# A change to a kernel

A Trainium2 kernel in raw Bass. Each change is traced through the code before it is run; then its result is given, and at the end why.

## The inputs

From the reference program:

~~~python
D_MODEL = 1024
BATCH = 1
SEQ = 128
DEPTH = 4
DEC_BATCH = 1
DEC_SEQ = 256
PAST_LEN = 128
GRID_W = 64
N_MIXERS = 3
N_POOL_LAYERS = (DEPTH + 2) // 3
N_MLSTM_LAYERS = (DEPTH + 1) // 3
N_MLA_LAYERS = DEPTH // 3
NORM_EPS = 1e-6
POOL_WINDOWS = (2, 4, 8, 16)
POOL_GROUPS = 4
POOL_GW = D_MODEL // POOL_GROUPS
MLSTM_HEADS = 4
MLSTM_DV = D_MODEL // MLSTM_HEADS
MLSTM_DK = MLSTM_DV // 2
MLSTM_CHUNK = 64
MLSTM_IN = 2 * MLSTM_HEADS * MLSTM_DK + 2 * MLSTM_HEADS * MLSTM_DV + 4 * MLSTM_HEADS
MLA_HEADS = 8
MLA_NOPE = 128
MLA_ROPE = 64
MLA_V = 128
MLA_Q_LORA = 512
MLA_KV_LORA = 256
MLA_IN = MLA_Q_LORA + MLA_KV_LORA + MLA_ROPE
ATTN_SCALE = (MLA_NOPE + MLA_ROPE) ** -0.5
ROPE_BASE = 10000.0
Q_BLOCK = 128
N_EXPERTS = 16
N_EXPERT_GROUPS = 4
EXPERTS_PER_GROUP = N_EXPERTS // N_EXPERT_GROUPS
TOP_K = 2
D_EXPERT = 256
kernel_name = "hybrid_pool_mlstm_mla_moe_diffusion_step"
~~~

The reference program's inputs, by name, type and shape:

~~~text
x_prompt: float32 [1, 128, 1024]
x_sample: float32 [1, 256, 1024]
state_mlstm_C: float32 [1, 1, 2, 4, 128, 256]
state_mlstm_n: float32 [1, 1, 2, 4, 128]
state_mlstm_m: float32 [1, 1, 2, 4]
cache_mla_ckv: float32 [1, 1, 128, 256]
cache_mla_kpe: float32 [1, 1, 128, 64]
c: float32 [1, 1024]
c_ctx: float32 [1024]
w_ada: float32 [4, 1024, 6144]
b_ada: float32 [4, 6144]
norm_mix: float32 [4, 1024]
norm_ffn: float32 [4, 1024]
norm_final: float32 [1024]
w_pool: float32 [2, 4, 256, 256]
pool_scale: float32 [2, 1024]
w_mlstm_in: float32 [1, 1024, 3088]
b_mlstm_gate: float32 [1, 4, 4]
mlstm_head_g: float32 [1, 1024]
w_mlstm_out: float32 [1, 1024, 1024]
w_mla_in: float32 [1, 1024, 832]
mla_q_g: float32 [1, 512]
mla_kv_g: float32 [1, 256]
w_mla_qb: float32 [1, 512, 1536]
w_mla_kvb: float32 [1, 256, 2048]
w_mla_out: float32 [1, 1024, 1024]
w_router: float32 [1024, 16]
b_router: float32 [16]
w_exp_gate: float32 [4, 16, 1024, 256]
w_exp_up: float32 [4, 16, 1024, 256]
w_exp_down: float32 [4, 16, 256, 1024]
~~~

## The kernel

This version passes the check below. Parts that the changes do not touch are left out, as marked.

~~~python
from contextlib import ExitStack
import numpy as np
import concourse.bass as bass
from concourse import mybir
F32 = mybir.dt.float32
U32 = mybir.dt.uint32
ALU = mybir.AluOpType
ACT = mybir.ActivationFunctionType
AX = mybir.AxisListType
P = 128
D = 1024
KC = D // P
CTX, LAT = 128, 256
TOK = CTX + LAT
NT = TOK // P
# ... lines 16 to 22 left out
MH, DK, DV = 4, 128, 256
# ... lines 24 to 46 left out
def constants():
    s = np.arange(P)
    ident = np.eye(P, dtype=np.float32)
# ... lines 50 to 53 left out
    for g, w in enumerate(WINDOWS):
# ... lines 55 to 60 left out
        band[:, g] = np.concatenate([full[i * P:(i + 1) * P, a:b] for i, (a, b) in enumerate(BAND)], 1)
# ... lines 62 to 80 left out
    return {"k_tri": tri, "k_base": base, "k_ident": ident, "k_mask": mask, "k_band": band, "k_trig": trig, "k_rot": rot, "k_sel": sel}
def build(nc, A, O, Xg, Yg):
    ctx = ExitStack()
    with ctx:
# ... lines 85 to 88 left out
        ps = [ctx.enter_context(nc.psum_tensor(f"bank{i}", [P, 512], F32)) for i in range(8)]
        xT = sb("xT", [P, KC, TOK])
        hT = sb("hT", [P, KC, TOK])
        scratch = sb("scratch", [P, KC * TOK])
        ring = sb("ring", [P, RING, UNIT])
        ident = sb("ident", [P, P])
# ... lines 95 to 120 left out
        rows = ctx.enter_context(nc.sbuf_tensor("sb_rows", [P, COLS], U32))
# ... lines 122 to 128 left out
        sq = scratch[:, :].rearrange("p (k t) -> p k t", k=KC)
        def view(off, *dims):
            n = int(np.prod(dims))
            assert off + n <= 14816, (off, dims)
            v = arena[:, off:off + n]
            if len(dims) == 2:
                v = v.rearrange("p (a b) -> p a b", a=dims[0])
            elif len(dims) == 3:
                v = v.rearrange("p (a b c) -> p a b c", a=dims[0], b=dims[1])
            elif len(dims) == 4:
                v = v.rearrange("p (a b c d) -> p a b c d", a=dims[0], b=dims[1], c=dims[2])
            return v
# ... lines 141 to 169 left out
        og = scratch[:, 0:NT * D].rearrange("p (t h d) -> p t h d", t=NT, h=MH)
        lg = scratch[:, 0:TOK]
# ... lines 172 to 174 left out
        rE = rB
        rA = grow[0:MH, 4:6, :]
        rS = grow[0:MH, 6:8, :]
# ... lines 178 to 184 left out
        qnT = scratch[:, 0:AH * TOK].rearrange("p (h t) -> p h t", h=AH)
# ... lines 186 to 200 left out
        aside = [[scratch[:, 0:1024], scratch[:, 1024:2048]], [scratch[:, 2048:3072], view(2048, 1024)],
# ... lines 202 to 222 left out
        wF = scratch[:, 0:UNIT]
# ... lines 224 to 234 left out
        gate_full = sem("gate_full"); gate_tok = sem("gate_tok"); turns_full = sem("turns_full")
        rows_done = sem("rows_done"); rowc_ready = sem("rowc_ready")
# ... lines 237 to 244 left out
        out_c = sem("out_c"); out_m = sem("out_m"); l_ready = sem("l_ready")
# ... lines 246 to 255 left out
        mask_ready = sem("mask_ready"); pos_full = sem("pos_full"); slots_ready = sem("slots_ready")
        paced = sem("paced"); acc_set = sem("acc_set"); acc_mixed = sem("acc_mixed"); tokens_out = sem("tokens_out")
        xg_in = [sem(f"xg_in{i}") for i in range(2)]; xt_full2 = sem("xgT_full"); xa_ready = sem("xa_ready"); xb_ready = sem("xb_ready")
        gu_full = sem("gu_full"); sil_ready = sem("sil_ready"); hid_ready = sem("hid_ready"); hidT_full = sem("hidT_full")
        hidT_ready = sem("hidT_ready"); yp_full = sem("yp_full"); ya_ready = sem("ya_ready"); yb_ready = sem("yb_ready")
        y_stored = [sem(f"y_stored{i}") for i in range(2)]; yg_in = [sem(f"yg_in{i}") for i in range(NT)]
        yw_ready = sem("yw_ready"); ys_ready = sem("ys_ready"); yc_full = sem("yc_full")
        f_comb = sem("f_comb"); f_combT = sem("f_combT"); f_combT_ready = sem("f_combT_ready"); f_rows = sem("f_rows")
        f_w = sem("f_w"); f_gu = sem("f_gu"); f_cb = sem("f_cb"); f_sg = sem("f_sg"); f_hid = sem("f_hid")
        f_y = sem("f_y"); f_yused = sem("f_yused"); f_zero = sem("f_zero"); f_step = sem("f_step"); experts_set = sem("experts_set"); side_in = sem("side_in"); spill_done = sem("spill_done")
# ... lines 266 to 275 stand in the diff
        mixed_done = {}
        n_mixed = 0
        for g in MIXED:
            for k in range(KC):
                n_mixed += len(ACC[g][1]) + (len(ACC[g][0]) if k else 0)
                mixed_done[g, k] = n_mixed
        units = []
        def slot(u):
            return ring[:, u % RING, :]
        def add(src, cols, release):
            units.append((src, cols, release))
        def ada_units(*groups):
            for g in groups:
                L, cols = g // 3, slice((g % 3) * UNIT, (g % 3 + 1) * UNIT)
                for k in range(KC):
                    add((A["w_ada"][L, k * P:(k + 1) * P, cols], 1, UNIT), UNIT, (ada_unit, KC * g + k + 1))
        def mixed_units(g, *rows):
            for k in rows:
                mixed_unit[g, k] = len(units)
                add((A["w_ada"][g // 3, k * P:(k + 1) * P, (g % 3) * UNIT:(g % 3 + 1) * UNIT], 1, UNIT), UNIT,
                    (acc_mixed, mixed_done[g, max(k, 1)]))
        n_y = 0
# ... lines 298 to 304 stand in the diff
        for L in range(LAYERS):
            kind, j = L % 3, L // 3
            if kind == 0:
                add((A["w_pool"][j].rearrange("g c d -> (g c) d"), KC, 256), 2048, (z_full, 12 * (j + 1)))
                if L == 0:
                    ada_units(1, 2)
            elif kind == 1:
                w = A["w_mlstm_in"][j]
                for i in range(4):
                    add((w[:, i * 256:(i + 1) * 256], KC, 256), 2048, (qk_full, 2 * (i + 1)))
                    if i:
                        mixed_units(4, *((0, 1), (2, 3), (4, 5))[i - 1])
                for i in range(4):
# ... lines 318 to 325 stand in the diff
                    add((A["w_mlstm_out"][j][:, i * 256:(i + 1) * 256], KC, 256), 2048, (y_full, n_y + 2 * (i + 1)))
            else:
                w = A["w_mla_in"][j]
                for i in range(3):
                    add((w[:, i * 256:(i + 1) * 256], KC, 256), 2048, (pl_full, NT * (i + 1)))
                    mixed_units(9, *((0, 1), (2, 3, 4), (5, 6, 7))[i])
                for i in range(4):
                    add((A["w_mla_qb"][j][:, i * 384:(i + 1) * 384], QL // P, 384), 1536, (qp_full, i + 1))
                    mixed_units(10, 2 * i, 2 * i + 1)
                for i in range(2):
                    add((A["w_mla_kvb"][j][:, i * 1024:(i + 1) * 1024], KVL // P, 1024), 2048, (vt_full, 4 * (i + 1)))
                for i in range(4):
                    mixed_units(11, 2 * i, 2 * i + 1)
# ... lines 339 to 396 left out
        def _(sp):
            def load(u):
                src, n, _ = units[u]
                ap, k, c = src[0:3]
# ... lines 401 to 405 left out
                if len(src) == 3:
                    ap = ap.rearrange("(k p) n -> p k n", p=P)
                elif src[4] < FIXED:
                    ap = ap[src[3], src[4]].rearrange("(p k) n -> p k n", p=P)
                else:
                    L, p = src[3:5]
# ... lines 412 to 418 left out
            def load_side(L):
                e = expert(L, ASIDE)
                for n, name in enumerate(("w_exp_gate", "w_exp_up", "w_exp_down")):
# ... lines 422 to 428 left out
                    else:
                        sp.dma_start(scratch[:, 0:UNIT] if n == 0 else view(0, UNIT), w).then_inc(side_in, 16)
            chosen = {}
            for t in range(NT):
                src = A["x_prompt"][0] if t == 0 else A["x_sample"][0, (t - 1) * P:t * P]
                sp.dma_start(x_in[:, t, :], src).then_inc(x_loaded, 16)
# ... lines 435 to 445 left out
        def _(pe):
# ... lines 447 to 457 left out
            def ada(g, *rows):
                for k in rows:
                    if k == 0 and g:
                        pe.wait_ge(mrow_ready, g)
                        pe.wait_ge(mod_added, g)
                    w = take()
                    for q in range(4):
                        ins = mm(ps[7][32 * q:32 * q + 2, :], cond[:, k, :], w[:, q * 512:(q + 1) * 512], k == 0, k == KC - 1)
                    ins.then_inc(ada_unit, 1)
            def ada_sum(g):
                pe.wait_ge(mrow_ready, g)
                pe.wait_ge(mod_added, g)
                pe.wait_ge(acc_mixed, mixed_done[g, KC - 1])
                for c in range(2):
                    for q in range(4):
                        ap, a = [(ap, a) for ap, a, b in ACC[g][c] if a <= q * 512 < b][0]
                        ins = mm(ps[7][32 * q:32 * q + 2, :], order[:, 4 - c:6 - c], ap[:, q * 512 - a:(q + 1) * 512 - a],
                                 c == 0, c == 1)
                ins.then_inc(ada_unit, KC)
            def ada_columns(g):
                pe.wait_ge(mrow_ready, g + 1)
                for j in range(4):
                    ins = pe.transpose(ps[7][:, j * P:(j + 1) * P], mrow[:, j * P:(j + 1) * P], ident[:, :])
                ins.then_inc(ada_full, 1)
# ... lines 482 to 510 left out
            def norm_routed(L, n):
# ... lines 512 to 515 left out
                for g in ADA_OUTPUT[L]:
                    ada_sum(g)
# ... lines 518 to 526 left out
            def project(r, src, ready, n_src):
                for i in range(4):
                    w = take().rearrange("p (k n) -> p k n", k=KC)
                    for b in range(2):
# ... lines 531 to 533 left out
                        for k in range(KC):
                            if c == 0:
                                pe.wait_ge(ready, n_src[k])
                            ins = mm(ps[c % 4][:, 0:TOK], w[:, k, b * P:(b + 1) * P], src(k), k == 0, k == KC - 1)
# ... lines 538 to 571 left out
            def pool_mixer(r):
# ... lines 573 to 576 left out
                if r == 0:
                    ada(1, 0, 1, 2, 3)
                    project_group(r, 0, w)
                    project_group(r, 1, w)
                    ada(1, 4, 5)
                    project_group(r, 2, w)
                    project_group(r, 3, w)
                    ada(1, 6, 7)
                    ada_columns(1)
# ... lines 586 to 596 left out
            def mlstm(r):
# ... lines 598 to 605 left out
                for g in range(4):
                    for t in range(NT):
                        ins = pe.transpose(ps[g][0:MH, t * P:(t + 1) * P], g_tok[:, t, g * 4:(g + 1) * 4], ident[:, :])
                ins.then_inc(turns_full, 1)
                for i in range(4):
                    w = take().rearrange("p (k n) -> p k n", k=KC) if i else w_first
                    for b in range(2):
                        c = 2 * i + b
                        if c == 0:
                            continue
                        if c >= 2:
                            pe.wait_ge(qk_ready, c - 1)
# ... lines 618 to 623 stand in the diff
                        c = NT * i + t
                        if c >= 2:
                            pe.wait_ge(v_ready, c - 1)
                        else:
                            pe.wait_ge(qk_ready, 7 + c)
# ... lines 629 to 642 stand in the diff
                        c = NT * i + t
                        pe.wait_ge(*((l_ready, c - 1) if c >= 2 else (v_ready, 11 + c)))
# ... lines 645 to 658 stand in the diff
                    state["item"] = n + 1
                    if n >= 3:
                        pe.wait_ge(*head_items[n - 3])
                    return ps[4 + n % 3]
                def scores_of(h):
                    for c, (a, t) in enumerate(((0, 0), (1, 1), (2, 2), (1, 2))):
                        mm(ps[0][:, c * P:(c + 1) * P], kT[:, h, a * P:(a + 1) * P], qT[:, h, t * P:(t + 1) * P], True, True)
                    mm(ps[1][:, 0:P], kT[:, h, 2 * P:3 * P], qT[:, h, P:2 * P], True, True)
                    pe.transpose(ps[1][:, P:2 * P], kT[:, h, 0:P], ident[:, :]).then_inc(s_full, 1)
                def maxima_of(h):
                    for d in range(2):
                        if h:
                            pe.wait_ge(w_ready, 2 * (h - 1) + d + 1)
                            pe.wait_ge(sw_ready, 2 * (h - 1) + d + 1)
                        mm(ps[2 + d][:, 0:TOK], sel[:, h, :], rM[:, d, :], True, True).then_inc(mbc_full, 1)
# ... lines 674 to 683 left out
                    if t:
                        pe.wait_ge(q_ready, 2 * h + d + 1)
                        ins = mm(b, qs[:, d, (t - 1) * P:t * P], cx[:, d, h, :], False, True)
                    ins.then_inc(p_full, 1)
                def turn_head(h):
                    pe.wait_ge(hn_ready, NT * (h + 1))
                    for b in range(2):
                        out = bank()
                        for t in range(NT):
                            ins = pe.transpose(out[:, t * P:(t + 1) * P], hs[:, t, h, b * P:(b + 1) * P], ident[:, :])
# ... lines 694 to 730 stand in the diff
                    if i < 3:
                        w = take().rearrange("p (k n) -> p k n", k=KC)
                    else:
                        w = w_kp
                    n = 256 if i < 3 else ROPE
                    for t in range(NT):
                        c = NT * i + t
                        if c >= 4:
                            pe.wait_ge(pl_ready, c - 3)
                        for k in range(KC):
# ... lines 741 to 745 left out
                for c in range(4):
                    pe.wait_ge(pl_ready, 9 + c)
                    for t in range(NT):
                        ins = pe.transpose(ps[c][:, t * P:(t + 1) * P], pl[:, t, c * P:(c + 1) * P], ident[:, :])
# ... lines 750 to 752 left out
                for c in range(2):
                    for s in range(4):
                        src = cache[:, c * P:(c + 1) * P] if s == 1 else \
                            pl[:, max(s - 1, 0), QL + c * P:QL + (c + 1) * P]
                        ins = pe.transpose(ps[4 + c][:, s * P:(s + 1) * P], src, ident[:, :])
                    ins.then_inc(ck_full, 1)
                pe.wait_ge(kp_ready, 1)
                for s in range(4):
                    ins = pe.transpose(ps[6][:, s * P:(s + 1) * P], kp2[:, s, :], ident[:, :])
# ... lines 762 to 771 left out
                for i in range(4):
# ... lines 773 to 790 left out
                    if i == 1:
                        rotate(0, kpT[:, KEYS - LAT:KEYS])
                        ada_sum(9)
                ada_columns(9)
# ... lines 795 to 822 left out
                ada_sum(10)
# ... lines 824 to 842 left out
                for c in range(NT * AH):
                    h, t = c // NT, c % NT
                    pe.wait_ge(p_ready, c + 1)
                    if t == 0:
                        if h >= 2:
                            pe.wait_ge(oT_ready, h - 1)
                        ins = pe.transpose(ps[5 + h % 2][:, 384:512], pr[:, c % 3, 0:P], ident[:, :])
                    else:
                        if t == 1 and h:
                            pe.wait_ge(pt_ready, 3 * h)
                        for s in range(3):
                            bank, o = (ps[3], s * 256) if s < 2 else (ps[4], 0)
                            ins = pe.transpose(bank[:, o + (t - 1) * P:o + t * P], pr[:, c % 3, s * P:(s + 1) * P], ident[:, :])
# ... lines 856 to 860 left out
                    if c == 1:
                        ada_columns(10)
                output(AH - 1)
                project(r, lambda k: hT[:, k, :], oT_ready, [k + 1 for k in range(KC)])
            def experts(L, n):
# ... lines 866 to 876 left out
                for c in (range(2 * NT) if L == 0 else TURNS):
# ... lines 878 to 884 left out
                    for k in range(4):
                        ins = pe.transpose(ps[c][:, k * P:(k + 1) * P],
                                           hT[:, 4 * (c % 2) + k, (c // 2) * P:(c // 2 + 1) * P], ident[:, :])
                    ins.then_inc(ht_full, 1)
                for g in ADA_WINDOW[L]:
                    ada(g, 4, 5)
                if L == 0:
                    count_picks()
                for g in ADA_WINDOW[L]:
                    ada(g, 6)
# ... lines 895 to 909 left out
                for g in ADA_WINDOW[L]:
                    ada(g, 7)
# ... lines 912 to 926 left out
                def tokens(o):
                    pe.wait_ge(xg_in[(o - 1) % 2], 16 * (HALF[(o - 1) % 2] * L + (o - 1) // 2 + 1))
                    for c in range(2):
                        for k in range(4):
                            ins = pe.transpose(ps[2 + c][:, k * P:(k + 1) * P], xg[:, (o - 1) % 2, (4 * c + k) * P:(4 * c + k + 1) * P],
                                               ident[:, :])
# ... lines 933 to 943 left out
                def turn_hidden(o):
                    pe.wait_ge(hid_ready, R + o + 1)
                    for f in range(2):
                        ins = pe.transpose(ps[4][:, f * P:(f + 1) * P], hid[:, f * P:(f + 1) * P], ident[:, :])
# ... lines 948 to 959 left out
                def turn_last():
                    pe.wait_ge(slots_ready, 6 * L + 5)
                    for t in range(NT):
                        ins = pe.transpose(ps[7][:, t * P:(t + 1) * P], last_pick[:, t, :], ident[:, :])
                    ins.then_inc(yc_full, 1)
                def combine():
# ... lines 966 to 972 left out
                    for c in range(KC):
                        for t in range(NT):
                            if c == 0 or c == 4 and t == NT - 1:
                                pe.wait_ge(ys_ready, 5 * L + t + 2 + c // 4)
                            ins = pe.matmul(bank[c][:, t * P:(t + 1) * P], yrow[t][0][:, c * P:(c + 1) * P], ident[:, :],
# ... lines 978 to 980 left out
                for g in ADA_WINDOW[L] + ADA_OUTPUT[L]:
                    ada_columns(g)
# ... lines 983 to 1004 left out
                with pe.If(over > 0):
                    pe.wait_ge(f_comb, L + 1)
                    pe.wait_ge(x_ready, 8 * (n + 2))
                    for t in range(NT):
                        ins = pe.transpose(ps[4][0:NE, t * P:(t + 1) * P], rt[:, 11, t * NE:(t + 1) * NE], ident[:, :])
# ... lines 1010 to 1041 left out
            pe.transpose(ps[6][:, 0:124], rows_in[0:124, 0, :], ident[0:124, 0:124])
            pe.transpose(ps[6][:, 128:224], rows_in[0:96, 1, :], ident[0:96, 0:96])
            pe.transpose(ps[6][:, 256:352], rows_in[0:96, 2, :], ident[0:96, 0:96]).then_inc(vec_t, 1)
            pe.wait_ge(x_loaded, 16 * NT)
            for c in range(KC):
                if c >= 4:
                    pe.wait_ge(x_ready, c - 3)
                for t in range(NT):
                    ins = pe.transpose(ps[c % 4][:, t * P:(t + 1) * P], x_in[:, t, c * P:(c + 1) * P], ident[:, :])
# ... lines 1051 to 1053 left out
            ada(0, *range(KC))
            ada_columns(0)
            for L in range(LAYERS):
# ... lines 1057 to 1061 left out
                if L == 0:
                    pe.wait_ge(const_in, 16 * NCONST)
                    ada(2, 0, 1, 2, 3, 4, 5)
                if L:
                    norm_routed(L, 2 * L + 1)
                else:
                    norm(1)
                    ada(2, 6, 7)
                    ada_columns(2)
                for g in ADA_WINDOW[L]:
                    ada(g, 0, 1, 2, 3)
                experts(L, 2 * L + 1)
            def final():
# ... lines 1075 to 1079 left out
                def turn(k):
                    for t in range(NT):
                        out, x = turned_x[t][k // 4][:, (k % 4) * P:(k % 4 + 1) * P], xT[:, k, t * P:(t + 1) * P]
                        if k < 4:
                            ins = pe.transpose(out, x, ident[:, :])
# ... lines 1085 to 1108 left out
        def _(act):
# ... lines 1110 to 1115 left out
            act.dma_start(ident[:, :], A["k_ident"]).then_inc(ident_in, 16)
# ... lines 1117 to 1131 left out
            def mod_rows(g):
                act.wait_ge(ada_unit, 8 * (g + 1))
                if g:
                    act.wait_ge(ada_full, g)
                act.activation(mrow[:, :], ps[7][:, :], ACT.Copy).then_inc(mrow_ready, 1)
            def mixed_first(g):
                i = MIXED.index(g)
                arrived(act, mixed_unit[g, 0])
                for ap, a, b in ACC[g][0]:
                    ins = act.activation(ap, slot(mixed_unit[g, 0])[:, a:b], ACT.Copy, scale=cond[:, 0, 0:1])
                ins.then_inc(acc_set, 1)
# ... lines 1143 to 1177 left out
            def mlstm(r):
                act.wait_ge(turns_full, 1)
                for d in range(2):
                    step(act.activation(rB[:, d, :], ps[2 * d + 1][0:MH, 0:TOK], ACT.Abs))
                settle()
                step(act.activation(rB, rB, ACT.Exp, scale=-1.0))
                settle()
                act.activation(rI, rB, ACT.Ln, bias=1.0).then_inc(softplus, 1)
                mixed_first(4)
                for c in range(8):
                    act.wait_ge(qk_full, c + 1)
                    dst = (qT if c < 4 else kT)[:, c % 4, :]
                    act.activation(dst, ps[5 + c % 2][:, 0:TOK], ACT.Copy, scale=float(DK ** -0.5) if c < 4 else 1.0).then_inc(qk_ready, 1)
# ... lines 1191 to 1204 stand in the diff
                act.wait_ge(rowc_ready, 1)
                def weights_of(h):
                    for d in range(2):
                        act.wait_ge(mm_ready, 2 * h + d + 1)
                        for a in range(NT):
                            act.activation(wgt[:, d, a * P:(a + 1) * P], wgt[:, d, a * P:(a + 1) * P], ACT.Exp, scale=-1.0,
                                           bias=rowc[:, d, 0, a, h:h + 1])
                        a, t = (1, 2) if d == 0 else (2, 1)
                        act.activation(wgt[:, d, 3 * P:4 * P], ps[2 + d][:, t * P:(t + 1) * P], ACT.Exp, scale=-1.0,
                                       bias=rowc[:, d, 0, a, h:h + 1]).then_inc(w_ready, 1)
# ... lines 1215 to 1218 left out
                        act.activation(qs[:, d, :], ps[2 + d][:, CTX:TOK], ACT.Exp, scale=-1.0,
                                       bias=m0_all[:, MH * d + h:MH * d + h + 1]).then_inc(sw_ready, 1)
                def turned_head(h):
                    for b in range(2):
                        c = 2 * h + b
                        act.wait_ge(hsT_full, c + 1)
                        n = head_items.index((hsT_ready, c + 1))
                        act.activation((qT if b == 0 else kT)[:, h, :], ps[4 + n % 3][:, 0:TOK], ACT.Copy,
                                       scale=vecs[:, 104 + c:105 + c]).then_inc(hsT_ready, 1)
                act.wait_ge(o_ready, 12)
# ... lines 1229 to 1237 stand in the diff
                            act.wait_ge(out_m, 32)
                        if h and c == NT:
# ... lines 1240 to 1247 stand in the diff
                        turned_head(h - 1)
                    act.wait_ge(ss_ready, NT * (h + 1))
                    for t in range(NT):
                        step(act.activation(ndb[:, t, 0:DV], hs[:, t, h, 0:DV], ACT.Square, accum_out=ssq[:, NT * h + t:NT * h + t + 1]))
                    settle()
                    ms, lo = ssq[:, NT * h:NT * (h + 1)], hrs[:, NT * h:NT * (h + 1)]
                    step(act.activation(lo, ms, ACT.Ln, scale=1.0 / DV, bias=eps[:, 0:1]))
                    settle()
                    step(act.activation(lo, lo, ACT.Copy, scale=-0.5))
                    settle()
                    for t in range(NT):
# ... lines 1259 to 1265 stand in the diff
                for c in range(12):
                    i, t = c // 3, c % 3
                    act.wait_ge(pl_full, c + 1)
                    n = 256 if i < 3 else ROPE
                    act.activation(pl[:, t, i * 256:i * 256 + n], ps[c % 4][:, 0:n], ACT.Copy).then_inc(pl_ready, 1)
                    if i in (1, 2):
                        o, n, g = (0, QL, 0) if i == 1 else (QL, KVL, 3)
                        act.wait_ge(pl_ready, c + 1)
                        step(act.activation(vt_early[:, 0:n], pl[:, t, o:o + n], ACT.Square, accum_out=acol[:, g + t:g + t + 1]))
                        settle()
# ... lines 1276 to 1285 left out
                mixed_first(10)
                nq = 0
                for i in range(4):
# ... lines 1289 to 1293 left out
                    if i == 2:
                        mod_rows(9)
# ... lines 1296 to 1300 left out
                mod_rows(10)
# ... lines 1302 to 1318 left out
                mixed_first(11)
            def experts(L, n):
                def turned_rows(half):
                    for i, c in enumerate(TURNS if L else range(2 * NT)):
# ... lines 1323 to 1361 left out
                for g in ADA_WINDOW[L] + ADA_OUTPUT[L]:
                    mod_rows(g)
# ... lines 1364 to 1390 left out
            mod_rows(0)
            for L in range(LAYERS):
# ... lines 1393 to 1397 left out
                if L == 0:
                    mod_rows(1)
# ... lines 1400 to 1404 left out
                if L == 0:
                    mod_rows(2)
# ... lines 1407 to 1414 left out
        def _(v):
# ... lines 1416 to 1423 left out
            step(v.tensor_reduce(fold[:, :], ident[:, :].rearrange("p (q x) -> p x q", q=4)[:, 0:32, :], AX.X, ALU.add))
# ... lines 1425 to 1437 left out
            def mod_columns(n):
                L, g = n // 3, n % 3
                v.wait_ge(ada_full, n + 1)
                cols = ps[7][:, :].rearrange("p (j q c) -> p q j c", j=4, q=4)[:, :, :, 0:2]
                v.tensor_tensor(mod[:, L, 16 * g:16 * (g + 1), :].rearrange("p (q j) c -> p q j c", q=4), cols,
                                b_ada[:, 48 * L + 16 * g:48 * L + 16 * (g + 1)].rearrange("p (q j) -> p q j", q=4)
                                .unsqueeze(3).to_broadcast([P, 4, 4, 2]), ALU.add).then_inc(mod_added, 1)
                v.wait_ge(mod_added, n + 1)
                if g == 1 and L % 3 == 0:
                    j = L // 3
                    step(v.tensor_tensor(gpool[:, j, :, :], mod[:, L, 16:24, :],
                                         vecs[:, 88 + 8 * j:96 + 8 * j].unsqueeze(2).to_broadcast([P, KC, 2]), ALU.mult))
                elif g != 1:
                    a, m, o = (0, 8, 16) if g == 0 else (1, 32, 48)
                    gain = vecs[:, o + 8 * L:o + 8 * L + 8].unsqueeze(2).to_broadcast([P, KC, 2])
                    step(v.scalar_tensor_tensor(out=amp[:, L, a, :, :], in0=mod[:, L, m:m + 8, :], scalar=1.0, in1=gain,
                                                op0=ALU.add, op1=ALU.mult))
                settle()
            def mix(g, *rows):
                i = MIXED.index(g)
                for k in rows:
                    w = slot(mixed_unit[g, k])
                    arrived(v, mixed_unit[g, k])
                    for c in (1, 0):
                        if c == 0 and k == 0:
                            continue
                        if c == 0 and k == 1:
                            v.wait_ge(acc_set, i + 1)
                        if c == 1 and k:
                            v.wait_ge(acc_mixed, mixed_done[g, k - 1] - (len(ACC[g][0]) if k > 1 else 0))
                        if c == 0 and k > 1:
                            v.wait_ge(acc_mixed, mixed_done[g, k - 1])
                        for ap, a, b in ACC[g][c]:
                            if k:
                                ins = v.scalar_tensor_tensor(out=ap, in0=w[:, a:b], scalar=cond[:, k, c:c + 1], in1=ap,
                                                             op0=ALU.mult, op1=ALU.add)
                            else:
                                ins = v.tensor_scalar(ap, w[:, a:b], cond[:, k, c:c + 1], None, ALU.mult)
                            ins.then_inc(acc_mixed, 1)
# ... lines 1477 to 1485 left out
            def residual(r, gate, src, wait, mixed):
                for g in mixed:
                    mix(g, 0)
                for c in range(KC):
# ... lines 1490 to 1493 left out
                    for q in range(2):
                        a, b = SPAN[q]
                        ins = v.scalar_tensor_tensor(out=xT[:, c, a:b], in0=src(c)[:, a:b], scalar=gate[:, c, q:q + 1],
                                                     in1=xT[:, c, a:b], op0=ALU.mult, op1=ALU.add)
                    ins.then_inc(x_ready, 1)
                    for g in mixed:
                        if c + 1 < KC:
                            mix(g, c + 1)
# ... lines 1502 to 1516 left out
            def pool_mixer(r):
# ... lines 1518 to 1520 left out
                if r == 0:
                    mod_columns(1)
            def mlstm(r):
# ... lines 1524 to 1528 left out
                v.wait_ge(turns_full, 1)
# ... lines 1530 to 1544 left out
                for d in range(2):
                    step(v.tensor_tensor(rA[:, d, :], ps[2 * d][0:MH, 0:TOK], rB[:, d, :], ALU.subtract))
                settle()
                for d in range(2):
                    for q in range(2):
                        step(v.tensor_tensor_scan(seq(rM, d, q), seq(rA, d, q), seq(rA, d, q),
                                                  0.0 if q == 0 else m0[:, d:d + 1], ALU.max, ALU.max))
                settle()
                step(v.tensor_tensor(rE[:, :, :], rM[:, :, :], rB, ALU.add))
                settle()
                v.tensor_copy(rS[:, :, 0:CTX], rM[:, :, 0:CTX])
                for d in range(2):
                    ins = v.tensor_scalar(rS[:, d, CTX:TOK], rM[:, d, CTX:TOK], m0[:, d:d + 1], None, ALU.subtract)
                ins.then_inc(rows_done, 1)
# ... lines 1559 to 1565 stand in the diff
                        v.wait_ge(at_ready, 3 * h)
                        v.wait_ge(kk_ready, 2 * h)
                    for d in range(2):
                        v.wait_ge(mbc_full, 2 * h + d + 1)
                        v.tensor_tensor(wgt[:, d, 0:TOK].rearrange("p (b t) -> p b t", b=NT),
                                        ps[2 + d][:, 0:TOK].rearrange("p (b t) -> p b t", b=NT),
                                        mask[:, d, :].unsqueeze(1).to_broadcast([P, NT, P]), ALU.add).then_inc(mm_ready, 1)
                def weighted(h):
                    v.wait_ge(s_full, h + 1)
                    if h:
                        v.wait_ge(p_full, 8 * (h - 1) + 2)
# ... lines 1577 to 1598 left out
                def divided(h, d):
                    v.wait_ge(nd_ready, 6 * h + NT * (d + 1))
                    part = hs[:, :, h, :] if d == 0 else ndb
                    den = part[:, :, DV:VX].rearrange("p t o -> p (t o)")
                    step(v.scalar_tensor_tensor(out=dabs[:, d, :], in0=den, scalar=-1.0, in1=den, op0=ALU.mult, op1=ALU.max)); settle()
                    step(v.tensor_tensor(dabs[:, d, :], dabs[:, d, :], rowc[:, d, 2, :, h], ALU.max)); settle()
                    step(v.reciprocal(drec[:, d, :], dabs[:, d, :])); settle()
                    for t in range(NT):
                        o = hs[:, t, h, 0:DV]
                        if d == 0:
                            step(v.tensor_scalar(o, o, drec[:, 0, t:t + 1], None, ALU.mult))
                        else:
                            v.scalar_tensor_tensor(out=o, in0=ndb[:, t, 0:DV], scalar=drec[:, 1, t:t + 1], in1=o,
                                                   op0=ALU.mult, op1=ALU.add).then_inc(ss_ready, 1)
                    settle()
                def gated(h):
                    for t in range(NT):
                        v.wait_ge(og_ready, NT * h + t + 1)
                        v.tensor_tensor(hs[:, t, h, 0:DV], hs[:, t, h, 0:DV], og[:, t, h, :], ALU.mult).then_inc(hn_ready, 1)
# ... lines 1618 to 1636 stand in the diff
                mix(9, 0, 1, 2, 3, 4)
                v.wait_ge(prs_ready, 1)
                for t in range(NT):
                    v.tensor_scalar(pl[:, t, 0:QL], pl[:, t, 0:QL], acol[:, 12 + t:13 + t], None, ALU.mult).then_inc(pn_ready, 1)
                mix(9, 5, 6)
                v.wait_ge(prs_ready, 2)
                for t in range(NT):
                    v.scalar_tensor_tensor(out=pl[:, t, QL:QL + KVL], in0=pl[:, t, QL:QL + KVL], scalar=acol[:, 15 + t:16 + t],
                                           in1=g_kv[:, :], op0=ALU.mult, op1=ALU.mult).then_inc(pn_ready, 1)
                v.wait_ge(pl_ready, 12)
# ... lines 1647 to 1651 left out
                mix(9, 7)
# ... lines 1653 to 1669 left out
                mix(10, 0, 1)
                positions(0)
                mix(10, 2, 3)
                rope(0, kpT[:, KEYS - LAT:KEYS])
                positions(1)
                mix(10, 4)
                positions(2)
                mix(10, 5)
# ... lines 1678 to 1681 left out
                mod_columns(9)
                for c in range(8):
                    if c == 4:
                        mix(10, 6, 7)
# ... lines 1686 to 1701 left out
                for c in range(NT * AH):
# ... lines 1703 to 1709 left out
                    if c == 2:
                        mod_columns(10)
# ... lines 1712 to 1714 left out
            def experts(L, n):
# ... lines 1716 to 1908 left out
                def add(t):
                    v.wait_ge(yg_in[t], 32 * (L + 1))
                    for i, (a, b) in enumerate(((0, D),) if t < NT - 1 else ((0, D // 2), (D // 2, D))):
# ... lines 1912 to 1917 left out
                for g in ADA_WINDOW[L] + ADA_OUTPUT[L]:
                    mod_columns(g)
# ... lines 1920 to 1937 left out
                if L == LAYERS - 1:
                    for k in range(4):
                        ins = v.tensor_scalar(gain_diag[:, k, :], ident[:, :], vecs[:, 84 + k:85 + k], None, ALU.mult)
# ... lines 1941 to 1987 left out
            mod_columns(0)
            for L in range(LAYERS):
# ... lines 1990 to 1993 left out
                if kind == 0:
                    pool_mixer(2 * L)
                elif kind == 1:
                    mlstm(2 * L)
                else:
                    mla(2 * L)
                if L == 1:
                    shift_copy(L, ps[5])
                if L:
                    router_weights(L)
# ... lines 2004 to 2010 stand in the diff
                else:
                    norm_routed(L, 2 * L + 1)
                experts(L, 2 * L + 1)
            v.wait_ge(mix_in, 48)
            for t in range(NT):
                v.wait_ge(turn_full, KC + 1)
                v.wait_ge(rstd_ready, 2 * LAYERS + 1)
                v.scalar_tensor_tensor(out=y_out[:, t, 0:D // 2], in0=turned_x[t][0][:, :], scalar=acol[:, 3 + t:4 + t],
                                       in1=gain_row, op0=ALU.mult, op1=ALU.mult).then_inc(yd_ready, 1)
        @block.gpsimd
        def _(g):
# ... lines 2022 to 2045 left out
            def experts(L):
# ... lines 2047 to 2086 left out
                with g.If(over > 0):
# ... lines 2088 to 2090 left out
                    with g.Fori(0, NE) as it:
                        for n, (name, k) in enumerate((("w_exp_gate", KC), ("w_exp_up", KC), ("w_exp_down", 2))):
# ... lines 2093 to 2110 left out
            with nc.allow_non_contiguous_dma(reason="eight floats"):
                g.wait_ge(rows_done, 1)
                g.dma_start(O["new_m"][0, 0, 0].rearrange("(h o) -> h o", o=1), rE[:, 0, CTX - 1:CTX]).then_inc(out_m, 16)
                g.dma_start(O["new_m"][0, 0, 1].rearrange("(h o) -> h o", o=1), rE[:, 1, 0:1]).then_inc(out_m, 16)
# ... lines 2115 to 2124 left out
            g.wait_ge(out_m, 32)
# ... lines 2126 to 2147 left out
def kernel(**inputs):
# ... lines 2149 to 2153 left out
    A = {name: nc.dram_tensor("in_" + name, a.shape, mybir.dt.from_np(a.dtype), kind="ExternalInput").ap()
# ... lines 2155 to 2161 left out
~~~

## The check

Each version is built for the chip and then run in the instruction-level simulator with its race detector on. The run must end, and the outputs must be finite and agree with the reference within bounds. A version can fail by a data race, a semaphore race, a deadlock, NaN or inf, wrong values, a read of memory that it has not written, or a refusal by the build. The simulator fills memory that was never written with NaN and refuses most reads of bytes that still belong to an earlier tile. The race detector takes semaphore waits and drains, with what follows from them, as order. Queue order serves between TensorE's matmuls and transposes, except in the row-tile case below; on another engine it does not order a compute instruction's write after an earlier compute instruction's read, whatever the distance. It also counts as data races, when nothing orders them, two engines on one PSUM bank and 32-partition quadrant, reads included; two matmuls from different row tiles of one tiling mode into one bank and quadrant; and two Pool instructions in which different Q7 cores both read or both write the same 16 partitions, the cores being counted from each operand's start partition. A wait on an engine's compute instruction covers its earlier compute instructions. Most reads of SBUF or PSUM bytes last written under another tensor's name are refused, padding included.

## Change 1, to the kernel above

~~~diff
--- before.py
+++ after.py
@@ -266,10 +266,12 @@
         yt_ready = sem("yt_ready"); yd_ready = sem("yd_ready"); out_y = sem("out_y")
         NCONST, NMLA = 8, 12
         in_squares = [[(scratch[:, 0:2048], 0, 2048)], [(scratch[:, 2048:3072], 0, 1024), (view(13512, 1024), 1024, 2048)]]
+        in_gates = [[(view(8204, 1024), 0, 1024), (scratch[:, 512:1024], 1024, 1536), (scratch[:, 1536:2048], 1536, 2048)],
+                    [(view(6156, 2048), 0, 2048)]]
         in_values = [[(view(9240, 2048), 0, 2048)], [(view(3072, 2048), 0, 2048)]]
         in_keys = [[(view(5568, 2048), 0, 2048)], [(view(7616, 2048), 0, 2048)]]
         in_latents = [[(hflat[:, 0:2048], 0, 2048)], [(hflat[:, 2048:3072], 0, 1024), (view(0, 1024), 1024, 2048)]]
-        ACC = {4: in_squares, 8: in_values, 9: in_keys, 10: in_latents, 11: in_keys}
+        ACC = {4: in_squares, 5: in_gates, 8: in_values, 9: in_keys, 10: in_latents, 11: in_keys}
         MIXED = tuple(ACC)
         ADA_OUTPUT = [(), (8,), (11,), ()]
         mixed_unit = {}
@@ -298,7 +300,7 @@
         moe_first = []
         aside_at = {}
         unit_at = {}
-        ADA_MIXER = [(), (5, 6, 7), (), ()]
+        ADA_MIXER = [(), (6, 7), (), ()]
         ADA_WINDOW = [(3,), (), (), ()]
         hold = {}
         ada_units(0)
@@ -318,8 +320,12 @@
                     add((w[:, 1024 + i * 256:1024 + (i + 1) * 256], KC, 256), 2048, (v_full, NT * (i + 1)))
                     if i == 0:
                         mixed_units(4, 6, 7)
+                    else:
+                        mixed_units(5, 2 * i - 2, 2 * i - 1)
                 for i in range(4):
                     add((w[:, 2048 + i * 256:2048 + (i + 1) * 256], KC, 256), 2048, (o_full, NT * (i + 1)))
+                    if i == 0:
+                        mixed_units(5, 6, 7)
                 ada_units(*ADA_MIXER[L])
                 for i in range(4):
                     mixed_units(8, 2 * i, 2 * i + 1)
@@ -618,6 +624,13 @@
                         for k in range(KC):
                             ins = mm(ps[5 + c % 2][:, 0:TOK], w[:, k, b * P:(b + 1) * P], hT[:, k, :], k == 0, k == KC - 1)
                         ins.then_inc(qk_full, 1)
+                pe.wait_ge(rows_done, 1)
+                for d in range(2):
+                    for q, src in enumerate((rA, rS, rE)):
+                        for t in range(NT):
+                            c = ((d * 3 + q) * NT + t) * MH
+                            ins = pe.transpose(ps[4][:, 64 + c:64 + c + MH], src[:, d, t * P:(t + 1) * P], ident[0:MH, 0:MH])
+                ins.then_inc(turns_full, 1)
                 for i in range(4):
                     w = take().rearrange("p (k n) -> p k n", k=KC)
                     for t in range(NT):
@@ -629,14 +642,10 @@
                         for k in range(KC):
                             ins = mm(ps[5 + c % 2][:, 0:DV], hT[:, k, t * P:(t + 1) * P], w[:, k, :], k == 0, k == KC - 1)
                         ins.then_inc(v_full, 1)
-                pe.wait_ge(rows_done, 1)
-                for d in range(2):
-                    for q, src in enumerate((rA, rS, rE)):
-                        for t in range(NT):
-                            c = ((d * 3 + q) * NT + t) * MH
-                            ins = pe.transpose(ps[4][:, 64 + c:64 + c + MH], src[:, d, t * P:(t + 1) * P], ident[0:MH, 0:MH])
-                ins.then_inc(turns_full, 1)
-                ada_sum(4)
+                        if c == 3:
+                            ada_sum(4)
+                        if c == 6:
+                            ada_columns(4)
                 for i in range(4):
                     w = take().rearrange("p (k n) -> p k n", k=KC)
                     for t in range(NT):
@@ -645,14 +654,16 @@
                         for k in range(KC):
                             ins = mm(ps[5 + c % 2][:, 0:DV], hT[:, k, t * P:(t + 1) * P], w[:, k, :], k == 0, k == KC - 1)
                         ins.then_inc(o_full, 1)
-                        if c == 4:
-                            ada_columns(4)
+                        if c == 2:
+                            ada_sum(5)
+                        if c == 5:
+                            ada_columns(5)
                 pe.wait_ge(rowc_ready, 1)
                 pe.wait_ge(gate_tok, 3)
                 pe.wait_ge(state_in, 64)
                 pe.wait_ge(pool_set, 41)
                 pe.wait_ge(l_ready, 12)
-                g4, g5, g6 = ADA_MIXER[1]
+                near, far_group = ADA_MIXER[1]
                 state["item"] = 0
                 def bank():
                     n = state["item"]
@@ -694,37 +705,39 @@
                         ins.then_inc(hsT_full, 1)
                 scores_of(0)
                 maxima_of(0)
-                ada(g4, 0, 1, 2, 3)
+                ada(near, 0, 1, 2, 3)
                 for h in range(MH):
                     pe.wait_ge(at_ready, 3 * (h + 1))
                     pe.wait_ge(kk_ready, 2 * (h + 1))
                     if h + 1 < MH:
                         scores_of(h + 1)
                     keys_of(h)
-                    if h + 1 < MH:
-                        maxima_of(h + 1)
+                    if h == 0:
+                        maxima_of(1)
+                    if h == 2:
+                        ada_columns(near)
                     for c in range(2 * NT):
                         numerator(h, c // NT, c % NT)
-                        if h % 2 == 0 and c == (2 if h == 0 else 3):
-                            ada(g4 + h // 2, 4, 5)
-                        if h % 2 and c == 0:
-                            ada(g4 + h // 2, 6, 7)
-                        if h % 2 and c == 4:
-                            ada_columns(g4 + h // 2)
-                        if h % 2 and c == 5:
-                            ada(g5 + h // 2, 0, 1)
-                        if h == 2 and c == 0:
-                            ada(g5, 2, 3)
+                        if h == 1 and c == 2:
+                            ada(near, 6, 7)
+                        if h == 2 and c == 3:
+                            ada(far_group, 0, 1)
+                    if h == 0:
+                        ada(near, 4, 5)
+                    if h == 2:
+                        ada(far_group, 2, 3)
                     if h:
                         turn_head(h - 1)
-                ada(g6, 2, 3, 4, 5, 6, 7)
+                    if h + 2 < MH:
+                        maxima_of(h + 2)
+                ada(far_group, 4, 5, 6, 7)
                 pe.transpose(ps[2][0:8, 0:P], nout, ident[:, :]).then_inc(turns_full, 1)
                 turn_head(MH - 1)
                 pe.wait_ge(hsT_ready, 8)
                 pe.wait_ge(n_copied, 1)
                 shift_logits(1, ps[5])
                 project(r, lambda k: (qT if k % 2 == 0 else kT)[:, k // 2, :], hsT_ready, [8] * KC)
-                ada_columns(g6)
+                ada_columns(far_group)
             def mla(r):
                 shift_logits(2, ps[7])
                 for i in range(4):
@@ -1191,14 +1204,17 @@
                 for c in range(12):
                     act.wait_ge(v_full, c + 1)
                     act.activation(vx[:, c % 3, c // 3, 0:DV], ps[5 + c % 2][:, 0:DV], ACT.Copy).then_inc(v_ready, 1)
+                    if c == 4:
+                        mod_rows(4)
+                        mixed_first(5)
                 for c in range(12):
                     o = og[:, c % 3, c // 3, :]
                     act.wait_ge(o_full, c + 1)
                     act.activation(o, ps[5 + c % 2][:, 0:DV], ACT.Exp, scale=-1.0).then_inc(l_ready, 1)
                     act.wait_ge(l_ready, c + 1)
                     act.activation(o, o, ACT.Ln, bias=1.0).then_inc(o_ready, 1)
-                    if c == 1:
-                        mod_rows(4)
+                    if c == 3:
+                        mod_rows(5)
                 act.wait_ge(gate_tok, 3)
                 rc = small[:, 48:120].rearrange("p (d n) -> p d n", d=2)[:, :, 24:36]
                 act.activation(rc, rc, ACT.Exp, scale=-1.0).then_inc(rowc_ready, 1)
@@ -1229,9 +1245,9 @@
                 weights_of(0)
                 carry_of(0)
                 for h in range(MH):
-                    if h + 1 < MH:
-                        weights_of(h + 1)
                     for c in range(2 * NT):
+                        if c == NT and h + 1 < MH:
+                            weights_of(h + 1)
                         d, t = c // NT, c % NT
                         act.wait_ge(p_full, 8 * h + c + 3)
                         if h == 0 and c == 0:
@@ -1240,8 +1256,8 @@
                             act.wait_ge(ss_ready, NT * h)
                         n = head_items.index((nd_ready, 6 * h + c + 1))
                         act.activation(hs[:, t, h, :] if d == 0 else ndb[:, t, :], ps[4 + n % 3][:, 0:VX], ACT.Copy).then_inc(nd_ready, 1)
-                        if h % 2 and c == NT - 1:
-                            mod_rows(ADA_MIXER[1][h // 2])
+                    if h == 1:
+                        mod_rows(ADA_MIXER[1][0])
                     if h + 1 < MH:
                         carry_of(h + 1)
                     if h:
@@ -1259,7 +1275,7 @@
                         o = og[:, t, h, :]
                         act.activation(o, o, ACT.Exp, scale=-1.0, bias=hrs[:, NT * h + t:NT * h + t + 1]).then_inc(og_ready, 1)
                 turned_head(MH - 1)
-                mod_rows(ADA_MIXER[1][2])
+                mod_rows(ADA_MIXER[1][1])
                 mixed_first(8)
             def mla(r):
                 mixed_first(9)
@@ -1559,7 +1575,10 @@
                 mix(4, *range(KC))
                 v.wait_ge(turns_full, 2)
                 v.tensor_copy(rowc.rearrange("p d k t h -> p (d k t h)"), ps[4][:, 64:136]).then_inc(gate_tok, 1)
+                mix(5, 0, 1, 2)
                 mod_columns(4)
+                mix(5, 3, 4, 5, 6, 7)
+                mod_columns(5)
                 v.wait_ge(state_in, 64)
                 def masked(h):
                     if h:
@@ -1618,19 +1637,22 @@
                 masked(0)
                 weighted(0)
                 carried(0)
+                masked(1)
                 for h in range(MH):
-                    if h + 1 < MH:
-                        masked(h + 1)
                     states(h)
+                    if h:
+                        gated(h - 1)
+                    divided(h, 0)
                     if h + 1 < MH:
                         weighted(h + 1)
-                    divided(h, 0)
-                    if h % 2:
-                        mod_columns(ADA_MIXER[1][h // 2])
+                    if h == 2:
+                        mod_columns(ADA_MIXER[1][0])
                     if h + 1 < MH:
                         carried(h + 1)
                     divided(h, 1)
-                    gated(h)
+                    if h + 2 < MH:
+                        masked(h + 2)
+                gated(MH - 1)
                 v.wait_ge(turns_full, 3)
                 v.tensor_copy(n_t[0:8, :], ps[2][0:8, 0:P]).then_inc(n_copied, 1)
             def mla(r):
@@ -2004,7 +2026,7 @@
                 residual(2 * L, gpool[:, L // 3, :, :] if kind == 0 else mod[:, L, 16:24, :], lambda c: ps[c % 4], 8 * L,
                          ADA_OUTPUT[L])
                 if kind == 1:
-                    mod_columns(ADA_MIXER[1][2])
+                    mod_columns(ADA_MIXER[1][1])
                 if L == 0:
                     mod_columns(2)
                     norm(1, amp[:, 0, 1, :, :])
~~~

### Trace

1. Hunks in order.
 - `in_gates`: 3 pieces for c=0 (view 8204, scratch 512:1024 and 1536:2048), one for c=1 (view 6156). `ACC` gains key 5.
 - `ADA_MIXER[1]` becomes (6, 7).
 - Unit list: group 5 rows follow v1, v2, v3 and o0.
 - PE: `rows_done` wait and ps[4] transposes move before the v loop; `ada_sum(4)` at v c=3, `ada_columns(4)` at v c=6; group 5 at o c=2 and c=5.
 - PE head loop: ada and `maxima_of` positions move.
 - ACT: `mod_rows(4)` and `mixed_first(5)` at v c=4, `mod_rows(5)` at o c=3; `weights_of(h+1)` inside the numerator loop; `mod_rows(6)` and `mod_rows(7)` moved or renamed.
 - DVE: `mix(5)`, `mod_columns(5)`; `masked`, `gated`, `weighted` reordered.

2. Counts. MIXED is now 4, 5, 8, 9, 10, 11, and `mixed_done` is cumulative in that order. Group 5 gives 1 increment at k=0 and 1+3 at each later k, 29 in all. `mix(5, …)` issues 1, then 1+3 per row: equal. `acc_set` for index 1 needs 2: `mixed_first(4)` then `mixed_first(5)`. Group 8 needs 3 and comes next. `ada_unit` reaches 40 after `ada_sum(4)`, 48 after `ada_sum(5)`, 56 and 64 after groups 6 and 7. `mod_rows(g)` waits 8(g+1): 40, 48, 56, 64. Agreement.

3. Does in_gates overwrite live in_squares data in scratch? ACT writes scratch 512:1024 in `mixed_first(5)`, after `mod_rows(4)` waited for `ada_unit` 40. That increment sits on the last matmul of `ada_sum(4)`, which itself waited for `acc_mixed` of all group 4 rows. Closed.

4. Does og overwrite in_gates? og[:, t, h, :] starts at 1024t+256h. For c=0..5 the ranges are 0:256, 1024:1280, 2048:2304, 256:512, 1280:1536, 2304:2560: disjoint from both pieces. c=6 writes 512:768, after `mod_rows(5)` at c=3 waited for `ada_unit` 48. Closed by that wait.

5. Views 6156:8204 and 8204:9228. The names of the arena owners are left out. qT and kT take 3072 floats and vx with VX=257 takes 3084, which would end at 6156; hs with 3084 would fill 6156:9240. This inference fits the printed offsets. hs is first written by ACT at head 0, after `mod_rows(5)`. Older readers in the arena stand in unseen lines; no fault can be named from them.

6. Moved ps[4] transposes. They read rA, rS, rE after `rows_done` 1, which DVE posts before `mix(4, …)` and which needs only softplus from ACT. DVE reads ps[4] after `turns_full` 2, and PE waits `gate_tok` 3 before `bank()` reuses ps[4]. The qk and v loops use ps[5] and ps[6]. Order kept.

7. Trips through v. PE c=3 then `ada_sum(4)`: needs `acc_mixed` for rows 6, 7, whose units lie right after v0, and `mix(4)` needs no later PE work. ACT c=4 then `mod_rows(4)` then unit m5_0, listed after v1. PE c=6 waits `v_ready` 5, already posted, then `ada_columns(4)` waits `mrow_ready` 5. DVE runs `mix(5, 0, 1, 2)`, whose row 1 needs `acc_set` 2 from ACT c=4, then `mod_columns(4)` for `ada_full` 5. No cycle; RING is left out, but every load here waits for earlier list entries whose releases do not depend on it for any ring of a few slots.

8. Trips through o. PE c=2, `ada_sum(5)`: `mod_added` 5 and rows 6, 7, listed after o0. ACT c=3 waits `o_full` 4, issued after the sum; `mod_rows(5)` finds 48 and `ada_full` 5. PE c=5 waits `l_ready` 4, then `mrow_ready` 6: posted after ACT c=3. `ada(6, 0)` waits `mod_added` 6, from DVE before `masked(0)`. ps[7] passes PE→ACT→PE→DVE under those semaphores, so no bank collision.

9. Head loop, bank order: keys, numerators, then `turn_head(h-1)`, unchanged, so `head_items` still matches. `maxima_of(1)` waits w/sw of head 0, posted before ACT's loop. `maxima_of(2)` at the end of h=0 waits `sw_ready` 3, 4 from `carry_of(1)`, which follows ACT's head 0 numerators. `weights_of(1)` at c=3 waits `mm_ready` 3, 4 from `masked(1)`, fed by `maxima_of(1)`. `weighted(1)` after `divided(0, 0)` needs `nd_ready` 3 and those weights. No cycle.

10. h=1: PE `ada(6, 6, 7)` at c=2 gives 56; ACT's `mod_rows(6)` follows its loop; DVE ends with `masked(3)`, fed by `maxima_of(3)` at PE's end of h=1, itself waiting `carry_of(2)`, which precedes `turned_head(0)`. PE `turn_head(0)` waits `hn_ready` 3 from `gated(0)`, early in DVE's h=1, whose `og_ready` comes from the end of ACT's h=0. Closed.

11. h=2: `ada_columns(6)` needs `mrow_ready` 7, posted. PE after c=3 runs `ada(7, 0)`, waiting `mod_added` 7. DVE reaches `mod_columns(6)` after `divided(2, 0)` (`nd_ready` 15, numerators 0..2) and `weighted(3)` (`p_full` 18, weights from ACT at c=3). Could `weighted(3)` wait for numerators c=4, 5 of head 2? That would be a cycle. The printed waits are only `s_full` and `p_full` 8(h-1)+2; the rest is left out. The printed wait covers just the keys of the previous head, which suggests two attention buffers. Open, but not shown.

12. Single buffers. wgt: `masked(h+2)` follows `weighted(h+1)` and waits `at_ready` 3(h+2) and `kk_ready` 2(h+2). drec[:, 1]: read by the `ss_ready` instructions of head h, rewritten in `divided(h+1, 1)`; the moved `gated(h)` lies between and waits `og_ready`, which follows ACT's `ss_ready` wait. qs: `carry_of(h+1)` still follows `p_full` 8h+8. ndb: ACT's `ss_ready` wait at c=NT remains. ps[2+d]: each rewrite waits both ACT readers, and DVE's read precedes `mm_ready`.

13. Tail: `ada(7, 4..7)`, `turn_head(3)`, `turned_head(3)`, `mod_rows(7)`, `ada_columns(7)`, `mod_columns(7)` after the residual; group 8 then sees 8 of each count. `gated(3)` waits `og_ready` 12, independent of PE's tail.

14. Weighing: no printed line fails. The riskiest access is in_gates inside scratch beside og, closed by `mod_rows(5)` at c=3; the residual risk is hidden waits in `weighted` and arena owners. The forecast is a pass.

Verdict before the run: it passes the check (chance of passing: 77 in 100).

### Result

The version failed with a data race.

~~~text
RaceCondition: Single-core race (core 0)
WRITE(sb_arena) without proper synchronization with prior op READ(sb_arena) that updates out_m to 16, but this WRITE only waited on out_m >= 0. The prior op is SDMA packets on SWDGE queue 0 (qPoolDynamic) engines 0,1,2,3 (#40 on engine 0).
Prior Instruction I-13593 :  PL DMACopy wait:S[rows_done]>=1 out=[dt.float32@out_new_m_set:[[1, 4], [1, 1]]] in=[dt.float32@sb_arena_set+7051:[[14816, 4], [1, 1]]] queue=qPoolDynamic mode=Copy oob_is_err=True cce_op=AluOpType.bypass single_packet=False ant_dge_precooked=False  update:S[out_m]+=16
Current Instruction I-11142 : DVE TensorScalarPtr wait:S[slot_in8]>=128 out=[dt.float32@sb_arena_set+6156:[[14816, 128], [1, 2048]]] in=[dt.float32@sb_ring_set+16384:[[24576, 128], [1, 2048]], dt.float32@sb_cond_set+1:[[16, 128], [1, 1]]] op0=AluOpType.mult reverse0=False op1=AluOpType.bypass reverse1=False apply_transpose=False is_tensor_scalar_addr=False is_scalar_tensor_tensor=False is_tensor_tensor_scan=False negate_second_output=False  update:S[acc_mixed]++1
~~~

## Trying a fix

The prior operation is the Pool DMA I-13593: after `rows_done` 1 it reads arena column 7051 on 4 partitions and adds 16 to `out_m`. That is `rE[:, 0, CTX - 1:CTX]`, so `rE` starts at 7051 - 127 = 6924; its partner `rE[:, 1, 0:1]` reads 6924 + 384 = 7308. The current DVE instruction I-11142 is row 0, c=1 of `mix(5, 0, 1, 2)`, writing 6156:8204 over both. DVE has waited for `turns_full` 2, which covers the PE transposes of `rE` but no DMA. The added `in_gates` view and that `mix` line set it off; the existing `out_m` 32 wait stands in ACT's head loop. DVE must wait for both DMAs before its first write there. ACT's piece, 8204:9228, lies beyond `rE`, which ends at 7692.

~~~diff
--- before.py
+++ after.py
@@ -1576,4 +1576,5 @@
                 v.wait_ge(turns_full, 2)
                 v.tensor_copy(rowc.rearrange("p d k t h -> p (d k t h)"), ps[4][:, 64:136]).then_inc(gate_tok, 1)
+                v.wait_ge(out_m, 32)
                 mix(5, 0, 1, 2)
                 mod_columns(4)
~~~

Count 32 takes both 16-count increments, so both reads of `rE` finish before the first write to 6156:8204, and later rows follow that write. The DMAs need only `rows_done` 1, which DVE posts before `mix(4, ...)`, so the wait should close no cycle; Pool's preceding work likely belongs to layer 0. No semaphore count changes. The remaining risk is another old arena reader or a hidden wait in the reordered head loop. A pass is more likely than not. Chance of passing: 77 in 100.

The patched version passed the check.

The pass confirms that the added `out_m` wait closes the race and that it brings no deadlock; the patched version was not run on a chip. It cures the fault and keeps the whole change. The definition of `rB` is left out, so the offset 7308 and the end 7692 assume contiguous rows of `TOK` floats, which the first try does not flag.

## Why change 1 failed

The deciding rule is on the DMA page of the Trainium skill: only the full completion increment shows that a DMA has finished. So an engine's write over the bytes that a DMA reads has to come after a wait or an explicit drain from which that DMA's completion follows, its own or one that it is ordered behind. Before the change, `act.wait_ge(out_m, 32)` gave that order ahead of the first printed hs write.

On a chip nothing orders the new write after the copies either, and new_m could receive gate sums; whether the delay of `mix(4, *range(KC))` usually hides it is not run.

The trace in hindsight. Step 5 went wrong. It placed hs at 6156:9240, over the new buffer, then wrote "Older readers in the arena stand in unseen lines; no fault can be named from them." One older reader is printed: the two `g.dma_start(O["new_m"]...)` lines with `.then_inc(out_m, 16)`. The change's diff also prints `if h == 0 and c == 0:`, and the kernel listing prints `act.wait_ge(out_m, 32)` directly below it, ahead of the first printed hs write. A wait for those copies there signals that rE likely lies under that write, so an earlier writer of the same range should be checked for the same wait. The failing version has none before `mix(5, 0, 1, 2)`.

Step 6 checked only PE as a reader of rE and closed with "Order kept"; that holds for ps[4] and the transposes, not for the DMA reads. Step 14 named scratch beside og as the riskiest access and left arena owners as a residual risk, without following the arena view to the printed copies. Its "no printed line fails" is false: the printed `mix(5, 0, 1, 2)` makes the racing write. The counts in steps 2 and 4 (29 increments, `ada_unit` 40 and 48, the og ranges) hold on recount.

To carry over. When a new buffer is laid over an arena range and written earlier than before, find each wait that guarded the old first write there, DMA completion semaphores included, and check that the new write is ordered after the same completions, by a wait on its own engine or through one that it follows.
